# A change to a kernel

A Trainium2 kernel in raw Bass. Each change is traced through the code before it is run; then its result is given, and at the end why.

## The inputs

From the reference program:

~~~python
D_MODEL = 1024
BATCH = 1
SEQ = 512
DEPTH = 2
DEC_BATCH = 1
DEC_SEQ = 256
PAST_LEN = 128
GRID_W = 64
NORM_EPS = 1e-6
GLA_HEADS = 4
GLA_DK = 64
GLA_DV = 128
GLA_RANK = 16
GLA_GATE_NORM = 16.0
GLA_CHUNK = 64
FNET_GROUPS = 4
FNET_GW = 128
ATTN_HEADS = 8
KV_HEADS = 2
HEAD_DIM = 128
ROPE_THETA = 10000.0
Q_BLOCK = 128
FFN_HIDDEN = -(-8 * D_MODEL // (3 * 256)) * 256
AB_IN = 2 * GLA_HEADS * GLA_DK + 2 * GLA_HEADS * GLA_DV + 2 * GLA_RANK + FNET_GROUPS * FNET_GW
AB_OUT = GLA_HEADS * GLA_DV + FNET_GROUPS * FNET_GW
C_IN = (ATTN_HEADS + 2 * KV_HEADS) * HEAD_DIM
kernel_name = 'hybrid_gla_fnet_axial_gqa_encoder'
_drawn_inputs = setup_inputs
def setup_inputs(seed: int = 0) -> dict:
    key = jax.random.key(seed)
    ks = jax.random.split(key, 24)
    ne = (DEPTH + 1) // 2
    no = DEPTH // 2
    f32 = jnp.float32
    def nrm(k, shape, scale):
        return jax.random.normal(k, shape, f32) * scale
    def gain(k, shape):
        return 1.0 + 0.01 * jax.random.normal(k, shape, f32)
    return {
        'x_prompt': nrm(ks[0], (BATCH, SEQ, D_MODEL), 1.0),
        'x_sample': nrm(ks[1], (DEC_BATCH, DEC_SEQ, D_MODEL), 1.0),
        'ab_norm': gain(ks[2], (ne, D_MODEL)),
        'ab_w_in': nrm(ks[3], (ne, D_MODEL, AB_IN), D_MODEL ** -0.5),
        'gla_up_f': nrm(ks[4], (ne, GLA_RANK, GLA_HEADS * GLA_DK), GLA_RANK ** -0.5),
        'gla_bias_f': nrm(ks[5], (ne, GLA_HEADS * GLA_DK), 0.1),
        'gla_up_b': nrm(ks[6], (ne, GLA_RANK, GLA_HEADS * GLA_DK), GLA_RANK ** -0.5),
        'gla_bias_b': nrm(ks[7], (ne, GLA_HEADS * GLA_DK), 0.1),
        'gla_out_norm': gain(ks[8], (ne, GLA_DV)),
        'ab_w_out': nrm(ks[9], (ne, AB_OUT, D_MODEL), AB_OUT ** -0.5),
        'c_norm': gain(ks[10], (no, D_MODEL)),
        'c_w_in': nrm(ks[11], (no, D_MODEL, C_IN), D_MODEL ** -0.5),
        'c_q_norm': gain(ks[12], (no, HEAD_DIM)),
        'c_k_norm': gain(ks[13], (no, HEAD_DIM)),
        'c_w_out': nrm(ks[14], (no, ATTN_HEADS * HEAD_DIM, D_MODEL), (ATTN_HEADS * HEAD_DIM) ** -0.5),
        'ffn_norm': gain(ks[15], (DEPTH, D_MODEL)),
        'ffn_w_gate': nrm(ks[16], (DEPTH, D_MODEL, FFN_HIDDEN), D_MODEL ** -0.5),
        'ffn_w_up': nrm(ks[17], (DEPTH, D_MODEL, FFN_HIDDEN), D_MODEL ** -0.5),
        'ffn_w_down': nrm(ks[18], (DEPTH, FFN_HIDDEN, D_MODEL), FFN_HIDDEN ** -0.5),
    }
def setup_inputs(seed=0):
    import zlib
    import numpy as np
    out = dict(_drawn_inputs(seed))
    spreads = {}
    factors = {'ab_norm': 5.455,
     'gla_bias_f': 4.393,
     'gla_bias_b': 4.549,
     'gla_out_norm': 8.0,
     'c_norm': 8.0,
     'c_q_norm': 23.482,
     'c_k_norm': 8.0,
     'ffn_norm': 5.987}
    for name, (base, spread) in spreads.items():
        noise = np.random.default_rng([zlib.crc32(name.encode()), seed]).standard_normal(out[name].shape)
        drawn = base * np.exp(spread * noise) if base else spread * noise
        out[name] = __import__('jax').numpy.asarray(drawn.astype(out[name].dtype))
    for name, factor in factors.items():
        out[name] = (out[name] * factor).astype(out[name].dtype)
    return out
~~~

## The kernel

This version passes the check below. Parts that the changes do not touch are left out, as marked.

~~~python
from contextlib import ExitStack
import numpy as np
import concourse.bass as bass
import concourse.mybir as mybir
from concourse.alu_op_type import AluOpType as ALU
ACT = mybir.ActivationFunctionType
F32 = mybir.dt.float32
F32R = mybir.dt.float32r
AX = mybir.AxisListType
P = 128
D = 1024
KT = D // P
SEQ, DEC = 512, 256
TOK = SEQ + DEC
TT = TOK // P
HALF = TOK // 2
HT = TT // 2
EPS = 1e-6
HEADS, DK, DV, RANK, CHUNK = 4, 64, 128, 16, 64
NCH = TOK // CHUNK
GATE_NORM = 16.0
FG, FW = 4, 128
AH, KVH, HD = 8, 2, 128
FFN = 2816
FT = FFN // P
CHUNKS = (8, 8, 6)
assert sum(CHUNKS) == FT
ROPE_THETA, GRID_W = 10000.0, 64
SLOT = KT * P
C_Q, C_K, C_V = 0, HEADS * DK, 2 * HEADS * DK
C_R = C_V + HEADS * DV
C_L = C_R + HEADS * DV
C_F = C_L + 2 * RANK
# ... lines 34 to 42 stand in the diff
        SEGMENTS += [("c", len(C_UNITS)), ("c_out", KT)]
    for _c, _t in enumerate(CHUNKS):
        SEGMENTS += [(f"gate_up{_l}{_c}", 2 * _t), (f"down{_l}{_c}", KT)]
SEGMENTS += [("store", KT)]
BASE, _n = {}, 0
for _name, _k in SEGMENTS:
    BASE[_name] = _n
    _n += _k
N_WEIGHTS = BASE["store"] - KT
FNET_END = BASE["ab_out"]
CHAIN = {"ab": 0, "o": 1, "ffn0": 1 + HEADS, "c": 2 + HEADS, "qk": 3 + HEADS, "ffn1": 3 + HEADS + len(QK)}
COL = {"ab": 0, "ffn0": KT, "c": 2 * KT, "ffn1": 3 * KT, "out": 4 * KT, "qn": 4 * KT + 1, "kn": 4 * KT + 2,
       "bias": 4 * KT + 3, "eps": 4 * KT + 7}
N_COL = 4 * KT + 8
SEQS = ((0, SEQ // CHUNK), (SEQ // CHUNK, NCH))
STATES = ([(c, c + 1, c == a) for a, b in SEQS for c in range(a, b - 1)],
          [(c, c - 1, c == b - 1) for a, b in SEQS for c in range(b - 1, a, -1)])
NS = len(STATES[0])
FIRSTS = ({a for a, _ in SEQS}, {b - 1 for _, b in SEQS})
STEPS, ITEMS, LAST_STEP = [], [], []
for _h in range(AH):
    for _s, _len in ((0, SEQ), (SEQ, DEC)):
        for _q in range(_len // P):
            STEPS.append((len(ITEMS), _h, _s, _len, _q))
        ITEMS.append((_h, _s, _len))
        LAST_STEP.append(len(STEPS) - 1)
HEAD_STEPS = len(STEPS) // AH
PLAN = {}
def _put(slot, *event):
    PLAN.setdefault(slot, []).append(event)
UNIT_OF = [n for n, _, _ in QK]
LAG = 3
for _i, (_n, _kind, _j) in enumerate(QK):
    _at = 8 * (_n + 1)
    if _kind == "q":
        for _r in range(HEAD_STEPS):
# ... lines 79 to 86 stand in the diff
        for _r in range(HEAD_STEPS):
            _put(_at + 11 + _r, "scores", _j * HEAD_STEPS + _r)
            _put(_at + 12 + _r, "softmax", _j * HEAD_STEPS + _r)
    _put(_at + 2, "sums", _i)
# ... lines 91 to 97 stand in the diff
    return n + 1 - max(0, min(n + 1, FNET_END) - BASE["fnet"])
def trunk_kernel(nc, x_prompt, x_sample, ab_w_in, ab_w_out, c_w_in, c_w_out, w_gate, w_up, w_down,
                 columns, up_pad, tables, rope, dft, y_prompt, y_sample):
    ctx = ExitStack()
    with ctx:
        place = [-(-nc.sbuf_base // 32) * 32]
        def at(name, shape, offset, dt=F32):
            return nc.alloc_sbuf_tensor_at(name, [P, *shape], dt, offset=offset)
        def fresh(nbytes):
            place[0] += -(-nbytes // 32) * 32
            return place[0] - -(-nbytes // 32) * 32
        KB3 = TOK * 4
        x = at("x", [KT, TOK], fresh(KT * KB3))
        A = fresh(2 * KT * KB3)
        B = fresh(2 * KT * KB3)
        Dreg = fresh(32768)
        Treg = fresh(6 * KB3)
# ... lines 115 to 117 left out
        rstd = at("rstd", [2, HALF], fresh(KB3))
        sumsq = at("sumsq", [TOK], fresh(KB3))
# ... lines 120 to 125 left out
        q_scale = at("q_scale", [AH, TT], fresh(AH * TT * 4))
# ... lines 127 to 132 left out
        pairA = at("pair_a", [KT, 2, TOK], A, F32R)
        pairB = at("pair_b", [KT, 2, TOK], B, F32R)
        T = [at(f"t{j}", [TOK], Treg + j * KB3) for j in range(6)]
        x_tok = at("x_tok", [TT, D], B)
        y_tok = at("y_tok", [TT, D], A)
        gcum = at("gcum", [4, TOK], B)
        q_ab = at("q_ab", [2, TOK], B + 4 * KB3)
        k_ab = at("k_ab", [2, TOK], B + 6 * KB3)
        v_ab = at("v_ab", [TT, HEADS * DV], B + 8 * KB3)
        r_ab = at("r_ab", [4, TOK], B + 12 * KB3)
        f_ab = at("f_ab", [FG, TOK], Dreg)
        o_ab = at("o_ab", [HEADS, TOK], Dreg + 4 * KB3)
        reset = at("reset", [2, TOK], Dreg + 8 * KB3)
        ranks = T[0]
        qpad = at("qpad", [HEADS, TOK], A)
        kin = at("kin", [2, TOK], A + 4 * KB3)
        kintok = at("kintok", [2, TT, 2, P], A + 6 * KB3)
        state = at("state", [NCH, 2, P], A + 10 * KB3)
        fpair = at("fpair", [2, 2, TOK], Dreg + 4 * KB3, F32R)
        wave = at("wave", [2, FG, TT, 2 * FW], A, F32R)
        kpair = at("kpair", [KVH, 2, TOK], Dreg, F32R)
        v_c = at("v_c", [TT, KVH * HD], Dreg + 4 * KB3)
# ... lines 155 to 161 stand in the diff
            return unit_ps[:, n % 2, :, 0:HALF]
        def two(ap):
            return ap.rearrange("p (a b) -> p a b", a=2)
        def sem(name):
            return ctx.enter_context(nc.semaphore(name))
        x_landed = [sem(f"x_landed{j}") for j in range(2)]
        tables_landed = sem("tables_landed")
        rope_landed = sem("rope_landed")
        weights_landed = [sem(f"weights_landed{j}") for j in range(2)]
        hi_split, lo_split = sem("hi_split"), sem("lo_split")
        unit_done, unit_read = sem("unit_done"), sem("unit_read")
        h_hi, h_lo = sem("h_hi"), sem("h_lo")
        sq_ready, sq_summed, sum_zeroed = sem("sq_ready"), sem("sq_summed"), sem("sum_zeroed")
        colsum_done, root_done, inv_done = sem("colsum_done"), sem("root_done"), sem("inv_done")
        bc_done, bc_read = sem("bc_done"), sem("bc_read")
        const_ready = sem("const_ready")
        half_done, half_read, q_scaled = sem("half_done"), sem("half_read"), sem("q_scaled")
# ... lines 179 to 199 left out
        pT_done, pT_read, pv_done, pv_hi, pv_lo = (sem("pT_done"), sem("pT_read"), sem("pv_done"), sem("pv_hi"),
                                                   sem("pv_lo"))
# ... lines 202 to 217 left out
        def _(sp):
            sp.dma_start(x_tok[:, 0:SEQ // P, :], x_prompt.rearrange("(m p) d -> p m d", p=P)).then_inc(x_landed[0], 16)
            sp.dma_start(x_tok[:, SEQ // P:, :], x_sample.rearrange("(m p) d -> p m d", p=P)).then_inc(x_landed[1], 16)
            def weights(w, src, kt, slot=None):
                s = w % 2 if slot is None else slot
                if slot is not None or w >= 2:
                    sp.wait_ge(lo_split, w - 1)
                sp.dma_start(raw[:, s, 0:kt, :], src.rearrange("(k p) n -> p k n", p=P)).then_inc(weights_landed[s], 16)
            def columns_of(w0, mat, count, kt):
                with sp.Fori(0, count // 2) as i:
                    for s in range(2):
                        weights(w0 + s + 2 * i, mat[:, bass.ds((2 * i + s) * P, P)], kt, slot=(w0 + s) % 2)
            for n, (_, _, c) in enumerate(AB_UNITS):
                weights(n, ab_w_in[:, c:c + P], KT)
            for j in range(6):
                w = BASE["fnet"] - KT + j
                sp.wait_ge(lo_split, w - 1)
                sp.dma_start(raw[:, w % 2, :, :], dft[j].rearrange("p (k n) -> p k n", k=KT)).then_inc(
                    weights_landed[w % 2], 16)
# ... lines 237 to 245 stand in the diff
                    with sp.Fori(0, tiles) as i:
                        for s, mat in enumerate((w_gate, w_up)):
                            weights(w0 + s + 2 * i, mat[layer][:, bass.ds((first + i) * P, P)], KT, slot=(w0 + s) % 2)
                    columns_of(BASE[f"down{layer}{c}"] - KT, w_down[layer][first * P:(first + tiles) * P, :], KT, tiles)
                    first += tiles
            for n in range(KT):
                sp.wait_ge(unit_read, reads(BASE["store"] + n))
                sl = slice(n * P, (n + 1) * P)
                sp.dma_start(y_prompt[:, sl].rearrange("(m p) d -> p m d", p=P),
                             y_tok[:, 0:SEQ // P, sl]).then_inc(y_stored, 16)
                sp.dma_start(y_sample[:, sl].rearrange("(m p) d -> p m d", p=P),
                             y_tok[:, SEQ // P:, sl]).then_inc(y_stored, 16)
            sp.wait_ge(y_stored, 32 * KT)
        @block.tensor
        def _(pe):
            def product3(out, w_hi, w_lo, m_hi, m_lo, start, stop):
                pe.matmul(out, w_hi, m_hi, start=start, stop=False)
                pe.matmul(out, w_hi, m_lo, start=False, stop=False)
                return pe.matmul(out, w_lo, m_hi, start=False, stop=stop)
            def linear(n, slot, pair, kt, waits, middle=None):
                pe.wait_ge(lo_split, n - KT + 1)
                pe.wait_ge(unit_read, waits[2])
                pe.wait_ge(waits[0], waits[1] - 1)
                for k in range(kt):
                    if k == kt - 1:
                        pe.wait_ge(waits[0], waits[1])
                    for h in range(2):
                        last = product3(unit_ps[:, slot, h, 0:HALF], whi[:, slot, k, :], wlo[:, slot, k, :],
                                        pair[:, k, 0, h * HALF:(h + 1) * HALF], pair[:, k, 1, h * HALF:(h + 1) * HALF],
                                        k == 0, k == kt - 1)
                last.then_inc(unit_done, 1)
# ... lines 277 to 308 left out
            for n in range(KT):
                if n >= 2:
                    pe.wait_ge(unit_read, reads(n - 2))
# ... lines 312 to 315 left out
            for j, (kind, _, _) in enumerate(AB_UNITS):
                n = BASE["ab"] + j
                waits = (h_lo, KT, reads(n - 2))
                if kind == "v":
                    linear_tokens(n, pairA, waits)
                else:
                    linear(n, n % 2, pairA, KT, waits)
                if j == 0:
                    trunk_norm(CHAIN["ab"], 0)
                if j in (2, 3):
                    pe.wait_ge(unit_read, reads(BASE["ab"]))
                    pe.wait_ge(bc_read, 1)
                    for t in range(2):
# ... lines 329 to 331 left out
                        for h in range(2):
                            last = pe.matmul(misc_ps[:, 2 * t + h, 0:HALF], upw[0:2 * RANK, dt, :],
                                             ranks[0:2 * RANK, h * HALF:(h + 1) * HALF], start=True, stop=True)
                        last.then_inc(z_done, 1)
            for d in range(2):
                for t in range(2):
# ... lines 338 to 341 left out
                    elif t == 1:
# ... lines 343 to 350 left out
                for i, (c, _, _) in enumerate(STATES[d]):
# ... lines 352 to 424 left out
            for g in range(FG):
                pe.wait_ge(mixed_lo, HEADS + g + 1)
                for k in range(4):
                    part, m = k // 2, SEQ // P + k % 2
# ... lines 429 to 435 left out
            def out_projection(seg, pair, ready, count, kt):
                n0 = BASE[seg]
                with pe.Fori(0, KT // 2) as i:
                    for s in range(2):
                        linear(n0 + s + 2 * i, (n0 + s) % 2, pair, kt, (ready, count, reads(n0 + s - 2) + 2 * i))
            def ffn(layer, g, r, pair, acts):
                done = FT * layer
                for c, tiles in enumerate(CHUNKS):
                    n0 = BASE[f"gate_up{layer}{c}"]
                    def gate_up(i, between=None):
                        for s in range(2):
                            linear(n0 + s + 2 * i, (n0 + s) % 2, pair, KT,
                                   (h_lo, KT * (r + 1), reads(n0 + s - 2) + 2 * i))
# ... lines 449 to 453 left out
                    done += tiles
                    out_projection(f"down{layer}{c}", acts, act_lo, done, tiles)
            out_projection("ab_out", pairB, mixed_lo, HEADS + 2 * FG, KT)
            ffn(0, CHAIN["ffn0"], 1, pairA, pairB)
            def head_sums(i):
                pe.wait_ge(qk_sq, i + 1)
                bank = 3 if QK[i][1] == "q" else 0
# ... lines 461 to 466 left out
            def turn(i, half):
                pe.wait_ge(qk_gain, i + 1)
                pe.wait_ge(root_done, CHAIN["qk"] + i + 1)
                if QK[i][1] == "q" and half:
                    pe.wait_ge(rot_read, 2 * i + 1)
                bank = 0 if QK[i][1] == "k" and half else 3
                pe.matmul(misc_ps[:, bank, 0:HALF], rot, T[2 + i % 2][:, half * HALF:(half + 1) * HALF],
                          start=True, stop=True).then_inc(rot_done, 1)
            def attention_scores(j):
                _, h, s0, ln, qt = STEPS[j]
# ... lines 477 to 479 left out
                q = slice(s0 + qt * P, s0 + (qt + 1) * P)
                kv = h // (AH // KVH)
                last = product3(misc_ps[:, j % 2, 0:ln], pairB[:, h, 0, q], pairB[:, h, 1, q],
                                kpair[:, kv, 0, s0:s0 + ln], kpair[:, kv, 1, s0:s0 + ln], True, True)
                last.then_inc(s_done, 1)
            def flip(j):
                ln = STEPS[j][3]
                pe.wait_ge(s_norm, j + 1)
                if j >= 2:
                    pe.wait_ge(pT_read, j - 1)
                for m in range(ln // P):
                    last = pe.transpose(flip_bank(j)[:, m * P:(m + 1) * P], probs[j % 3][:, m * P:(m + 1) * P], ident)
                last.then_inc(pT_done, 1)
            def values(a):
                h, s0, ln = ITEMS[a]
                kv = h // (AH // KVH)
                pe.wait_ge(pT_read, LAST_STEP[a] + 1)
                if a:
# ... lines 498 to 504 stand in the diff
                    if what == "sums":
                        head_sums(i)
                    elif what == "turn":
                        if QK[i][1] == "k" and not half[0]:
                            broadcast(CHAIN["qk"] + i)
                        turn(i, *half)
                    elif what == "scores":
                        attention_scores(i)
                    elif what == "flip":
                        flip(i)
                    elif what == "values":
                        values(i)
            pe.wait_ge(unit_read, reads(BASE["c"] - 1))
            for j, (kind, _, _) in enumerate(C_UNITS):
                n = BASE["c"] + j
                pe.wait_ge(lo_split, n - KT + 1)
                for slot in range(8):
                    half = slot // 4
                    if j and slot == 0:
                        pe.wait_ge(half_read, j)
                    if j and slot == 4:
                        pe.wait_ge(unit_read, reads(n - 1))
                    if kind == "v":
                        for q in range(6 * slot, 6 * slot + 6):
                            m, k = q // KT, q % KT
                            last = product3(unit_ps[:, 0, half, (m % HT) * P:(m % HT + 1) * P],
# ... lines 531 to 542 stand in the diff
                        trunk_norm(CHAIN["c"], 2)
                    between(8 * j + slot)
# ... lines 545 to 551 stand in the diff
                pe.wait_ge(unit_read, max(reads(n - 2), reads(BASE["store"] - KT + f)))
                for m in range(TT):
                    last = pe.transpose(unit_ps[:, n % 2, m // HT, (m % HT) * P:(m % HT + 1) * P],
                                        x[:, f, m * P:(m + 1) * P], ident)
                last.then_inc(unit_done, 1)
        @block.scalar
        def _(act):
            act.dma_start(tab[:, :, :], tables.rearrange("p (a b) -> p a b", a=4)).then_inc(tables_landed, 16)
            act.dma_start(cols[:, :], columns).then_inc(tables_landed, 16)
            act.dma_start(upw[0:2 * RANK, :, :], up_pad.rearrange("p (a b) -> p a b", a=4)).then_inc(tables_landed, 16)
            def split_hi(w, slot=None, turn=None):
                s = w % 2 if slot is None else slot
                act.wait_ge(weights_landed[s], 16 * ((w // 2 if turn is None else turn) + 1))
                if slot is not None or w >= 2:
                    act.wait_ge(unit_done, w - 2 + KT + 1)
                act.activation(whi[:, s, :, :], raw[:, s, :, :], ACT.Copy).then_inc(hi_split, 1)
            def ahead(n):
                if n - KT + 2 < N_WEIGHTS:
# ... lines 570 to 588 left out
            for f in range(KT):
                finish(f, reads(f), 0, "ab", pairA, f)
            root_of(CHAIN["ab"], D)
            for j, (kind, k, _) in enumerate(AB_UNITS):
# ... lines 593 to 605 left out
                if kind == "r":
                    act.wait_ge(unit_read, reads(n))
                    act.activation(r_ab[:, k, :], r_ab[:, k, :], ACT.Silu).then_inc(r_silu, 1)
            act.wait_ge(pad_zeroed, 4)
            for d in range(2):
                for t in range(2):
# ... lines 612 to 619 left out
                    end = slice(CHUNK - 1, TOK, CHUNK) if d == 0 else slice(0, TOK, CHUNK)
                    act.activation(dec[:, dt, :], gcum[:, dt, end], ACT.Exp, scale=1.0 / GATE_NORM).then_inc(decay_ready, 1)
                for t in range(2):
                    act.wait_ge(kT_done, 2 * d + t + 1)
                    for b in range(2):
                        for e in range(2):
                            rows = slice(e * CHUNK, (e + 1) * CHUNK)
                            last = act.activation(kintok[rows, t, b * HT:(b + 1) * HT, e, :],
                                                  misc_ps[rows, b, 0:HALF].rearrange("p (m k) -> p m k", m=HT), ACT.Copy)
# ... lines 629 to 636 left out
            for h in range(HEADS):
# ... lines 638 to 640 left out
                act.activation(pairB[:, h, 0, :], T[4][:, :], ACT.Copy).then_inc(mixed_hi, 1)
# ... lines 642 to 656 left out
            for part, (s0, ln) in enumerate(((0, SEQ), (SEQ, DEC))):
                if part:
                    ahead(BASE["fnet"] + 5)
                for g in range(FG):
                    token_product(act, part, g)
                    act.activation(pairB[:, HEADS + g, 0, s0:s0 + ln], misc_ps[:, g, 0:ln], ACT.Copy).then_inc(mixed_hi, 1)
            def out_projection(seg, r=None, gain=None, pair=None):
                n0 = BASE[seg]
                if seg == "down12":
                    for s in range(KT - 2):
                        ahead(n0 + s)
                    return
                with act.Fori(0, KT // 2) as i:
                    for s in range(2):
                        ahead_loop(n0, s, i)
                        if r is not None:
                            finish(KT * r + s + 2 * i, reads(n0 + s) + 2 * i, r, gain, pair, s + 2 * i)
            def ffn(layer, g, acts, nxt):
                root_of(g, D)
                done = FT * layer
                for c, tiles in enumerate(CHUNKS):
                    n0 = BASE[f"gate_up{layer}{c}"]
                    with act.Fori(0, tiles) as i:
                        ahead_loop(n0, 0, i)
                        act.wait_ge(unit_read, reads(n0) + 2 * i)
                        act.activation(T[0][:, :], T[0][:, :], ACT.Silu).then_inc(silu_done, 1)
                        ahead_loop(n0, 1, i)
                        act.wait_ge(prod_done, done + 1 + i)
                        act.activation(acts[:, i, 0, :], T[1][:, :], ACT.Copy).then_inc(act_hi, 1)
                    done += tiles
                    out_projection(f"down{layer}{c}", *(nxt if c == 2 and nxt else ()))
            out_projection("ab_out", 1, "ffn0", pairA)
            ffn(0, CHAIN["ffn0"], pairB, (2, "c", pairA))
            def head_evacuate(i, n):
# ... lines 691 to 696 left out
                col = COL["qn" if QK[i][1] == "q" else "kn"]
                act.activation(T[2 + i % 2][:, :], T[0][:, :], ACT.Copy, scale=cols[:, col:col + 1]).then_inc(qk_gain, 1)
            def head_root(i):
                g = CHAIN["qk"] + i
                bank = 3 if QK[i][1] == "q" else 0
                act.wait_ge(colsum_done, g + 1)
                act.wait_ge(inv_done, g - 1)
                act.activation(root[:, g % 2, :], misc_ps[:, bank, 0:2 * TT:2], ACT.Sqrt, scale=1.0 / HD,
                               bias=cols[:, COL["eps"]:COL["eps"] + 1]).then_inc(root_done, 1)
            def head_hi(i):
                if QK[i][1] == "k":
                    act.wait_ge(bc_read, broadcasts(CHAIN["qk"] + i))
                else:
                    act.wait_ge(qk_sum, i + 1)
                pair = kpair[:, QK[i][2]] if QK[i][1] == "k" else pairB[:, QK[i][2]]
                act.activation(pair[:, 0, :], T[4][:, :], ACT.Copy).then_inc(qk_hi, 1)
            def exponentials(j):
                _, h, s0, ln, qt = STEPS[j]
                act.wait_ge(s_neg, j + 1)
                if j >= 3:
                    act.wait_ge(pT_done, j - 2)
                act.activation(probs[j % 3][:, 0:ln], misc_ps[:, j % 2, 0:ln], ACT.Exp,
                               scale=q_scale[:, h, s0 // P + qt:s0 // P + qt + 1], bias=negmax[:, j % 2, 1:2],
                               accum_out=expsum[:, j % 2, 0:1]).then_inc(s_exp, 1)
# ... lines 721 to 729 stand in the diff
                act.wait_ge(pv_done, a + 1)
                act.activation(pairB[:, h, 0, s0:s0 + ln], values_bank[:, 0:ln], ACT.Copy).then_inc(pv_hi, 1)
            root_of(CHAIN["c"], D)
            for slot in range(SLOTS):
                j = slot // 8 - 1
                if slot % 8 == 0 and 0 <= j < len(C_UNITS):
                    ahead(BASE["c"] + j)
                    if j in UNIT_OF:
                        act.wait_ge(unit_read, reads(BASE["c"] + j))
                        head_evacuate(UNIT_OF.index(j), BASE["c"] + j)
                for what, i, *half in PLAN.get(slot, ()):
                    if what == "sums":
                        head_root(i)
                    elif what == "split":
                        head_hi(i)
                    elif what == "scores":
                        exponentials(i)
                    elif what == "flip":
                        flipped(i)
                    elif what == "values":
                        result_hi(i)
            out_projection("c_out", 3, "ffn1", pairA)
            ffn(1, CHAIN["ffn1"], pairB, None)
        @block.vector
        def _(dve):
# ... lines 755 to 776 left out
            def trunk_norm(g):
# ... lines 778 to 781 left out
                dve.tensor_copy(rstd[:, :, :], misc_ps[:, 1:3, 0:HALF]).then_inc(bc_read, 1)
                dve.wait_ge(bc_read, broadcasts(g))
            def token_major(n, out):
                for h in range(2):
                    last = dve.tensor_tensor(out[:, h * HT:(h + 1) * HT, :],
                                             unit_ps[:, n % 2, h, 0:HALF].rearrange("p (m e) -> p m e", m=HT),
# ... lines 788 to 792 left out
            dve.memset(reset[:, 0, 0:TOK:CHUNK], 0.0).then_inc(reset_ready, 1)
            dve.memset(reset[:, 1, CHUNK - 1:TOK:CHUNK], 0.0).then_inc(reset_ready, 1)
# ... lines 795 to 797 left out
            for f in range(KT):
                dve.wait_ge(unit_done, f + 1)
                dve.tensor_copy(two(x[:, f, :]), ups(f)).then_inc(unit_read, 1)
                if f:
                    gain_lo(f - 1, "ab", pairA, f - 1)
            gain_lo(KT - 1, "ab", pairA, KT - 1)
            trunk_norm(CHAIN["ab"])
            dve.wait_ge(reset_ready, 3)
            for j, (kind, k, _) in enumerate(AB_UNITS):
                n = BASE["ab"] + j
                dve.wait_ge(unit_done, n + 1)
                if kind == "l":
                    dve.tensor_tensor(two(ranks[0:2 * RANK, :]), ups(n)[0:2 * RANK], rstd[0:2 * RANK], ALU.mult).then_inc(unit_read, 1)
                elif kind == "q":
                    dve.scalar_tensor_tensor(two(q_ab[:, k, :]), ups(n), DK ** -0.5, rstd[:, :, :], ALU.mult,
                                             ALU.mult).then_inc(unit_read, 1)
                elif kind == "v":
                    token_major(n, v_ab[:, :, k * DV:(k + 1) * DV])
                else:
                    out = {"k": k_ab, "r": r_ab, "f": f_ab}[kind]
                    dve.tensor_tensor(two(out[:, k, :]), ups(n), rstd[:, :, :], ALU.mult).then_inc(unit_read, 1)
                ahead(n)
                if j in (2, 3):
                    d = j - 2
                    for dt in (2 * d, 2 * d + 1):
                        dve.wait_ge(z_done, dt + 1)
                        bank = 2 * (dt % 2)
                        dve.tensor_scalar(two(gcum[:, dt, :]), misc_ps[:, bank:bank + 2, 0:HALF],
                                          cols[:, COL["bias"] + dt:COL["bias"] + dt + 1], None, ALU.add).then_inc(z_read, 1)
                    for dt in (2 * d, 2 * d + 1):
# ... lines 828 to 834 left out
                        dve.tensor_tensor_scan(gcum[:, dt, ::step], reset[:, d, ::step], T[5][:, ::step], 0.0, ALU.mult,
                                               ALU.add).then_inc(gate_summed, 1)
            added = 0
            dve.wait_ge(pad_zeroed, 4)
            for d in range(2):
# ... lines 840 to 849 left out
                for i, (c, nxt, first) in enumerate(STATES[d]):
# ... lines 851 to 853 left out
                    if not first:
                        dve.wait_ge(state_sum, NS * d + i)
                        dve.tensor_tensor(T[5][:, 0:2 * P].rearrange("p (t e) -> p t e", t=2), kv, state[:, c, :, :],
                                          ALU.add).then_inc(kv_added, 1)
# ... lines 858 to 869 left out
                for m in range(TT):
# ... lines 871 to 877 left out
                    else:
                        dve.wait_ge(o_read, TT)
                        dve.tensor_tensor(o, out, o, ALU.add).then_inc(o_read, 1)
# ... lines 881 to 883 left out
            for h in range(HEADS):
# ... lines 885 to 890 left out
                dve.tensor_tensor(two(T[5][:, :]), two(o_ab[:, h, :]), misc_ps[:, 1:3, 0:HALF], ALU.mult).then_inc(bc_read, 1)
# ... lines 892 to 897 left out
                dve.tensor_tensor(pairB[:, h, 1, :], T[4][:, :], pairB[:, h, 0, :].bitcast(F32), ALU.subtract).then_inc(mixed_lo, 1)
# ... lines 899 to 913 left out
            for part, (s0, ln) in enumerate(((0, SEQ), (SEQ, DEC))):
                if part:
                    ahead(BASE["fnet"] + 5)
                for g in range(FG):
                    dve.wait_ge(mixed_hi, HEADS + FG * part + g + 1)
                    dve.tensor_tensor(pairB[:, HEADS + g, 1, s0:s0 + ln], misc_ps[:, g, 0:ln],
                                      pairB[:, HEADS + g, 0, s0:s0 + ln].bitcast(F32), ALU.subtract).then_inc(mixed_lo, 1)
            def out_projection(seg, r=None, gain=None, pair=None):
                n0 = BASE[seg]
                dve.wait_ge(unit_read, reads(n0 - 1))
                def add(n, slot, tile):
                    dve.wait_ge(unit_done, n + 1)
                    dve.tensor_tensor(two(x[:, tile, :]), unit_ps[:, slot, :, 0:HALF], two(x[:, tile, :]),
                                      ALU.add).then_inc(unit_read, 1)
                if seg == "down12":
                    for s in range(KT):
                        add(n0 + s, (n0 + s) % 2, s)
                        ahead(n0 + s)
                    return
                with dve.Fori(0, KT // 2) as i:
                    for s in range(2):
                        add(n0 + s + 2 * i, (n0 + s) % 2, s + 2 * i)
                        ahead_loop(n0, s, i)
                        if r is not None:
                            gain_lo(KT * r + s + 2 * i, gain, pair, s + 2 * i)
            def ffn(layer, g, nxt):
                trunk_norm(g)
                done = FT * layer
                for c, tiles in enumerate(CHUNKS):
                    n0 = BASE[f"gate_up{layer}{c}"]
                    def gate_up(i, earlier=True):
                        dve.wait_ge(unit_done, n0 + 1 + 2 * i)
                        if earlier:
                            dve.wait_ge(prod_done, done + i)
                        dve.tensor_tensor(two(T[0][:, :]), ups(n0), rstd[:, :, :], ALU.mult).then_inc(unit_read, 1)
                        ahead_loop(n0, 0, i)
                        dve.wait_ge(unit_done, n0 + 2 + 2 * i)
                        if earlier:
                            dve.wait_ge(act_lo, done + i)
                        dve.tensor_tensor(two(T[1][:, :]), ups(n0 + 1), rstd[:, :, :], ALU.mult).then_inc(unit_read, 1)
                        ahead_loop(n0, 1, i)
                    gate_up(0, done > 0)
                    with dve.Fori(1, tiles) as i:
                        gate_up(i)
                    done += tiles
                    out_projection(f"down{layer}{c}", *(nxt if c == 2 and nxt else ()))
            out_projection("ab_out", 1, "ffn0", pairA)
            ffn(0, CHAIN["ffn0"], (2, "c", pairA))
            def evacuate_half(j, half):
                n, (kind, k, _) = BASE["c"] + j, C_UNITS[j]
                ps = unit_ps[:, 0, half, 0:HALF]
                dve.wait_ge(unit_done if half else half_done, n + 1 if half else j + 1)
                if kind == "v":
# ... lines 967 to 972 stand in the diff
                    done = dve.tensor_tensor(T[0][:, half * HALF:(half + 1) * HALF], ps, rstd[:, half, :], ALU.mult)
                done.then_inc(unit_read if half else half_read, 1)
            def head_inverse(i):
                g = CHAIN["qk"] + i
                if QK[i][1] == "k":
                    inverse(g)
                    return
                dve.wait_ge(root_done, g + 1)
                dve.reciprocal(q_scale[:, QK[i][2], :], root[:, g % 2, :]).then_inc(inv_done, 1)
                dve.wait_ge(inv_done, g + 1)
                dve.tensor_scalar(q_scale[:, QK[i][2], :], q_scale[:, QK[i][2], :], HD ** -0.5, None,
                                  ALU.mult).then_inc(q_scaled, 1)
            def turned(i, half):
                tokens = slice(half * HALF, (half + 1) * HALF)
                bank = 0 if QK[i][1] == "k" and half else 3
                dve.wait_ge(rot_done, 2 * i + half + 1)
                dve.tensor_tensor(T[1][:, tokens], misc_ps[:, bank, 0:HALF], ropes[:, 1, tokens], ALU.mult).then_inc(rot_read, 1)
                if QK[i][1] == "k" and half:
                    dve.wait_ge(qk_sum, i + 1)
                    dve.wait_ge(bc_done, broadcasts(CHAIN["qk"] + i))
                    dve.tensor_tensor(two(T[4][:, :]), two(T[4][:, :]), misc_ps[:, 1:3, 0:HALF], ALU.mult).then_inc(bc_read, 1)
            def largest(j):
                _, h, s0, ln, qt = STEPS[j]
# ... lines 996 to 998 left out
                dve.reduce_max(negmax[:, j % 2, 0:1], misc_ps[:, j % 2, 0:ln], AX.X).then_inc(s_max, 1)
                dve.wait_ge(s_max, j + 1)
                dve.tensor_scalar(negmax[:, j % 2, 1:2], negmax[:, j % 2, 0:1],
                                  q_scale[:, h, s0 // P + qt:s0 // P + qt + 1], -1.0, ALU.mult, ALU.mult).then_inc(s_neg, 1)
            def normalized(j):
                ln = STEPS[j][3]
# ... lines 1005 to 1007 left out
                dve.tensor_scalar(probs[j % 3][:, 0:ln], probs[j % 3][:, 0:ln], expsum[:, j % 2, 1:2], None,
                                  ALU.mult).then_inc(s_norm, 1)
            def result_lo(a):
                h, s0, ln = ITEMS[a]
                dve.wait_ge(pv_hi, a + 1)
                dve.tensor_tensor(pairB[:, h, 1, s0:s0 + ln], values_bank[:, 0:ln],
                                  pairB[:, h, 0, s0:s0 + ln].bitcast(F32), ALU.subtract).then_inc(pv_lo, 1)
            trunk_norm(CHAIN["c"])
            dve.wait_ge(rope_landed, 16)
            for slot in range(SLOTS):
                j = slot // 8
                if slot % 8 == 0 and 0 < j <= len(C_UNITS):
                    evacuate_half(j - 1, 1)
                    ahead(BASE["c"] + j - 1)
                elif slot % 8 == 4 and j < len(C_UNITS):
                    evacuate_half(j, 0)
                for what, i, *half in PLAN.get(slot, ()):
                    if what == "sums":
                        head_inverse(i)
                    elif what == "turn":
                        turned(i, *half)
                    elif what == "scores":
                        largest(i)
                    elif what == "softmax":
                        normalized(i)
                    elif what == "result":
                        result_lo(i)
            out_projection("c_out", 3, "ffn1", pairA)
            ffn(1, CHAIN["ffn1"], None)
            for f in range(KT):
                n = BASE["store"] + f
                dve.wait_ge(unit_done, n + 1)
                for h in range(2):
                    last = dve.tensor_copy(y_tok[:, h * HT:(h + 1) * HT, f * P:(f + 1) * P],
                                           unit_ps[:, n % 2, h, 0:HALF].rearrange("p (m e) -> p m e", m=HT))
                last.then_inc(unit_read, 1)
        @block.gpsimd
        def _(pool):
            def sum_squares(f):
                pool.wait_ge(sq_ready, f + 1)
                pool.tensor_tensor(sumsq[:, :], sumsq[:, :], T[2][:, :], ALU.add).then_inc(sq_summed, 1)
# ... lines 1049 to 1073 left out
            def ffn(layer):
                done = FT * layer
                for c, tiles in enumerate(CHUNKS):
                    n0 = BASE[f"gate_up{layer}{c}"]
                    with pool.Fori(0, tiles) as i:
                        pool.wait_ge(silu_done, done + 1 + i)
                        pool.wait_ge(unit_read, reads(n0 + 1) + 2 * i)
                        pool.tensor_tensor(T[1][:, :], T[0][:, :], T[1][:, :], ALU.mult).then_inc(prod_done, 1)
                        pool.wait_ge(act_hi, done + 1 + i)
                        pool.tensor_tensor(pairB[:, i, 1, :], T[1][:, :], pairB[:, i, 0, :].bitcast(F32),
                                           ALU.subtract).then_inc(act_lo, 1)
                    done += tiles
            squares(1, CHAIN["ab"])
            ffn(0)
            squares(2, CHAIN["ffn0"])
            pool.wait_ge(h_lo, KT * 3)
            pool.dma_start(ropes[:, :, :], rope.rearrange("p (a t) -> p a t", a=2)).then_inc(rope_landed, 16)
            pool.wait_ge(rope_landed, 16)
            for i, (_, kind, k) in enumerate(QK):
                pair = kpair[:, k] if kind == "k" else pairB[:, k]
                pool.wait_ge(qk_gain, i + 1)
                if i:
                    pool.wait_ge(qk_lo, i)
                pool.tensor_tensor(T[4][:, :], T[2 + i % 2][:, :], ropes[:, 0, :], ALU.mult).then_inc(qk_cos, 1)
                pool.wait_ge(qk_cos, i + 1)
                pool.wait_ge(rot_read, 2 * i + 2)
# ... lines 1100 to 1106 stand in the diff
    ident = np.eye(P)
    i = np.arange(P)
    same = (i[:, None] // CHUNK) == (i[None, :] // CHUNK)
    forward = same & (i[:, None] <= i[None, :])
    backward = same & (i[:, None] >= i[None, :])
    rot = np.zeros((P, P))
    q = HD // 4
    for half in (0, HD // 2):
        for k in range(q):
            rot[half + q + k, half + k] = -1.0
            rot[half + k, half + q + k] = 1.0
    return np.concatenate([ident, forward, backward, rot], axis=1).astype(np.float32)
def _rope():
    half = HD // 2
    inv = (np.float32(ROPE_THETA) ** (-np.arange(0, half, 2, dtype=np.float32) / np.float32(half))).astype(np.float32)
    t = np.concatenate([np.arange(SEQ), np.arange(DEC)])
    out = []
    for fn in (np.cos, np.sin):
        rows = []
        for d in range(HD):
            pos = (t // GRID_W if d < half else t % GRID_W).astype(np.float32)
            rows.append(fn(pos * inv[d % (half // 2)]))
        out.append(np.stack(rows))
    return np.concatenate(out, axis=1).astype(np.float32)
def _dft():
# ... lines 1132 to 1136 left out
    c, s = cs(SEQ)
    both = (np.concatenate([c, -s]) / np.sqrt(SEQ * FW)).reshape(8, P, SEQ)
# ... lines 1139 to 1141 left out
    both = (np.concatenate([c, -s]) / np.sqrt(DEC * FW)).reshape(4, P, DEC)
    out[5] = np.concatenate(list(both), axis=1)
    return out.astype(np.float32)
def kernel(x_prompt, x_sample, ab_norm, ab_w_in, gla_up_f, gla_bias_f, gla_up_b, gla_bias_b, gla_out_norm, ab_w_out,
           c_norm, c_w_in, c_q_norm, c_k_norm, c_w_out, ffn_norm, ffn_w_gate, ffn_w_up, ffn_w_down):
# ... lines 1147 to 1157 left out
    arrays = {
        "in_x_prompt": np.asarray(x_prompt)[0], "in_x_sample": np.asarray(x_sample)[0],
        "in_ab_w_in": np.asarray(ab_w_in)[0], "in_ab_w_out": np.asarray(ab_w_out)[0],
        "in_c_w_in": np.asarray(c_w_in)[0], "in_c_w_out": np.asarray(c_w_out)[0],
# ... lines 1162 to 1167 left out
    args = [nc.dram_tensor(k, v.shape, mybir.dt.from_np(v.dtype), kind="ExternalInput").ap() for k, v in arrays.items()]
    for name, n in (("out_prompt", SEQ), ("out_sample", DEC)):
        args.append(nc.dram_tensor(name, (n, D), F32, kind="ExternalOutput").ap())
# ... lines 1171 to 1173 left out
~~~

## The check

Each version is built for the chip and then run in the instruction-level simulator with its race detector on. The run must end, and the outputs must be finite and agree with the reference within bounds. A version can fail by a data race, a semaphore race, a deadlock, NaN or inf, wrong values, a read of memory that it has not written, or a refusal by the build. The simulator fills memory that was never written with NaN and refuses most reads of bytes that still belong to an earlier tile. The race detector takes semaphore waits and drains, with what follows from them, as order. Queue order serves between TensorE's matmuls and transposes, except in the row-tile case below; on another engine it does not order a compute instruction's write after an earlier compute instruction's read, whatever the distance. It also counts as data races, when nothing orders them, two engines on one PSUM bank and 32-partition quadrant, reads included; two matmuls from different row tiles of one tiling mode into one bank and quadrant; and two Pool instructions in which different Q7 cores both read or both write the same 16 partitions, the cores being counted from each operand's start partition. A wait on an engine's compute instruction covers its earlier compute instructions. Most reads of SBUF or PSUM bytes last written under another tensor's name are refused, padding included.

## Change 1, to the kernel above

~~~diff
--- before.py
+++ after.py
@@ -34,9 +34,10 @@
 AB_UNITS = ([("l", 0, C_L)] + [("q", j, C_Q + P * j) for j in range(2)] + [("k", j, C_K + P * j) for j in range(2)]
             + [("v", j, C_V + P * j) for j in range(4)] + [("r", j, C_R + P * j) for j in range(4)]
             + [("f", j, C_F + P * j) for j in range(4)])
+EARLY_UNITS, EARLY_KT = 3, AH - 3
 C_UNITS = ([("k", j, (AH + j) * HD) for j in range(KVH)] + [("v", j, (AH + KVH + j) * HD) for j in range(KVH)]
-           + [("q", j, j * HD) for j in range(AH)])
-QK = [(n, kind, j) for n, (kind, j, _) in enumerate(C_UNITS) if kind != "v"]
+           + [("q", j, j * HD) for j in range(AH)] + [("o", j, j * P) for j in range(EARLY_UNITS)])
+QK = [(n, kind, j) for n, (kind, j, _) in enumerate(C_UNITS) if kind in "qk"]
 SEGMENTS = [("load", KT), ("ab", len(AB_UNITS)), ("fnet", 6), ("ab_out", KT)]
 for _l in range(2):
     if _l:
@@ -79,8 +80,8 @@
             _t = _j * HEAD_STEPS + _r
             _put(_at + 11 + _r + LAG, "flip", _t)
             if _t in LAST_STEP:
-                _put(_at + 12 + _r + LAG, "values", LAST_STEP.index(_t))
-                _put(_at + 13 + _r + LAG, "result", LAST_STEP.index(_t))
+                _put(_at + 13 + _r + LAG, "values", LAST_STEP.index(_t))
+                _put(_at + 14 + _r + LAG, "result", LAST_STEP.index(_t))
 for _i, (_n, _kind, _j) in enumerate(QK):
     _at = 8 * (_n + 1)
     if _kind == "q":
@@ -91,7 +92,7 @@
     _put(_at + (4 if _kind == "q" else 5), "turn", _i, 0)
     _put(_at + (6 if _kind == "q" else 5), "turn", _i, 1)
     _put(_at + 8, "split", _i)
-SLOTS = max(PLAN) + 1
+SLOTS = max(max(PLAN), 8 * len(C_UNITS)) + 1
 def broadcasts(g):
     return g + 1 if g < CHAIN["qk"] + KVH else CHAIN["qk"] + KVH + (g == CHAIN["ffn1"])
 def reads(n):
@@ -155,7 +156,8 @@
         ropes = at("ropes", [2, TOK], Dreg + 6 * KB3)
         probs = [T[5], sumsq, upw]
         probs = [probs[0][:, 0:SEQ], probs[1][:, 0:SEQ], probs[2][:, :, :].rearrange("p a b -> p (a b)")]
-        probsT = at("probs_t", [4, SEQ], Dreg + 8 * KB3)
+        probsT = [at("probs_t", [4, SEQ], Dreg + 8 * KB3),
+                  at("sample_t", [11, TOK], Treg + 5 * KB3)[:, 0:11:10, SEQ:TOK]]
         unit_ps = ctx.enter_context(nc.psum_tensor("unit_ps", [P, 2, 2, 512], F32))
         misc_ps = ctx.enter_context(nc.psum_tensor("misc_ps", [P, 4, 512], F32))
         def ups(n):
@@ -237,9 +239,14 @@
             columns_of(BASE["ab_out"] - KT, ab_w_out, KT, KT)
             for layer in range(2):
                 if layer:
-                    for n, (_, _, c) in enumerate(C_UNITS):
-                        weights(BASE["c"] - KT + n, c_w_in[:, c:c + P], KT)
-                    columns_of(BASE["c_out"] - KT, c_w_out, KT, KT)
+                    for n, (kind, _, c) in enumerate(C_UNITS):
+                        if kind == "o":
+                            weights(BASE["c"] - KT + n, c_w_out[0:EARLY_KT * P, c:c + P], EARLY_KT)
+                        else:
+                            weights(BASE["c"] - KT + n, c_w_in[:, c:c + P], KT)
+                    for n in range(KT):
+                        first = EARLY_KT if n < EARLY_UNITS else 0
+                        weights(BASE["c_out"] - KT + n, c_w_out[first * P:, n * P:(n + 1) * P], KT - first)
                 first = 0
                 for c, tiles in enumerate(CHUNKS):
                     w0 = BASE[f"gate_up{layer}{c}"] - KT
@@ -498,7 +505,7 @@
                     pe.wait_ge(pv_lo, a)
                 for m in range(ln // P):
                     last = pe.matmul(values_bank[:, 0:ln], v_c[:, s0 // P + m, kv * HD:(kv + 1) * HD],
-                                     probsT[:, m, 0:ln], start=m == 0, stop=m == ln // P - 1)
+                                     probsT[a % 2][:, m, 0:ln], start=m == 0, stop=m == ln // P - 1)
                 last.then_inc(pv_done, 1)
             def between(slot):
                 for what, i, *half in PLAN.get(slot, ()):
@@ -531,12 +538,16 @@
                                             pairA[:, k, 0, m * P:(m + 1) * P], pairA[:, k, 1, m * P:(m + 1) * P],
                                             whi[:, n % 2, k, :], wlo[:, n % 2, k, :], k == 0, k == KT - 1)
                     else:
-                        for k in (2 * (slot % 4), 2 * (slot % 4) + 1):
+                        kt = EARLY_KT if kind == "o" else KT
+                        moving = pairB if kind == "o" else pairA
+                        for k in range(kt * (slot % 4) // 4, kt * (slot % 4 + 1) // 4):
+                            if kind == "o":
+                                pe.wait_ge(pv_lo, 2 * (k + 1))
                             if j == 0:
                                 pe.wait_ge(h_lo, 2 * KT + k + 1)
                             tokens = slice(half * HALF, (half + 1) * HALF)
                             last = product3(unit_ps[:, 0, half, 0:HALF], whi[:, n % 2, k, :], wlo[:, n % 2, k, :],
-                                            pairA[:, k, 0, tokens], pairA[:, k, 1, tokens], k == 0, k == KT - 1)
+                                            moving[:, k, 0, tokens], moving[:, k, 1, tokens], k == 0, k == kt - 1)
                     if slot % 4 == 3:
                         last.then_inc(unit_done if half else half_done, 1)
                     if j == 0 and slot == 4:
@@ -545,7 +556,10 @@
             for slot in range(8 * len(C_UNITS), SLOTS):
                 between(slot)
             pe.wait_ge(pv_lo, len(ITEMS))
-            out_projection("c_out", pairB, pv_lo, len(ITEMS), KT)
+            for j in range(KT):
+                n = BASE["c_out"] + j
+                first = EARLY_KT if j < EARLY_UNITS else 0
+                linear(n, n % 2, pairB[:, first:, :, :], KT - first, (pv_lo, len(ITEMS), reads(n - 2 + (j == 0))))
             ffn(1, CHAIN["ffn1"], 3, pairA, pairB)
             for f in range(KT):
                 n = BASE["store"] + f
@@ -721,9 +735,9 @@
             def flipped(j):
                 a, _, _, ln, qt = STEPS[j]
                 act.wait_ge(pT_done, j + 1)
-                if a:
-                    act.wait_ge(pv_done, a)
-                act.activation(probsT[:, 0:ln // P, qt * P:(qt + 1) * P],
+                if a >= 2:
+                    act.wait_ge(pv_done, a - 1)
+                act.activation(probsT[a % 2][:, 0:ln // P, qt * P:(qt + 1) * P],
                                flip_bank(j)[:, 0:ln].rearrange("p (m q) -> p m q", q=P), ACT.Copy).then_inc(pT_read, 1)
             def result_hi(a):
                 h, s0, ln = ITEMS[a]
@@ -967,6 +981,9 @@
                     tiles = slice(half * HT, (half + 1) * HT)
                     done = dve.tensor_tensor(v_c[:, tiles, k * HD:(k + 1) * HD], ps.rearrange("p (m e) -> p m e", m=HT),
                                              inv_tok[:, tiles].unsqueeze(2).to_broadcast([P, HT, P]), ALU.mult)
+                elif kind == "o":
+                    done = dve.tensor_tensor(x[:, k, half * HALF:(half + 1) * HALF], ps,
+                                             x[:, k, half * HALF:(half + 1) * HALF], ALU.add)
                 else:
                     if not half and UNIT_OF.index(j):
                         dve.wait_ge(qk_gain, UNIT_OF.index(j))
@@ -1100,7 +1117,7 @@
                 pool.tensor_tensor(T[4][:, :], T[4][:, :], T[1][:, :], ALU.add).then_inc(qk_sum, 1)
                 pool.wait_ge(qk_hi, i + 1)
                 pool.tensor_tensor(pair[:, 1, :], T[4][:, :], pair[:, 0, :].bitcast(F32), ALU.subtract).then_inc(qk_lo, 1)
-            pool.wait_ge(pT_done, len(STEPS))
+            pool.wait_ge(pv_done, len(ITEMS))
             squares(3, CHAIN["c"])
             ffn(1)
 def _tables():
~~~

### Trace

1. Hunks in order.
 - `C_UNITS` gains three "o" units; `QK` keeps only the k and q kinds.
 - "values" and "result" move one slot later; `SLOTS` is at least 8·15+1.
 - `probsT` becomes two buffers, the second a strided view of `sample_t` over the T and sumsq regions.
 - SP loads `c_w_out` in split heights (5 rows of tiles early, then 3 for tiles 0..2 and 8 for the others).
 - PE `values` reads `probsT[a % 2]`.
 - PE unit loop: "o" multiplies `pairB`, with waits on `pv_lo`.
 - PE c_out becomes eight static `linear` calls.
 - ACT `flipped` waits on `pv_done` a-1.
 - DVE adds "o" units into `x`.
 - Pool waits on `pv_done` instead of `pT_done` before `squares(3, ...)`.

2. Numbering. Segments start at load 0, ab 8, fnet 25, ab_out 31, gate_up00 39, down00 55, then 63, 79, 87, 99 and c 107. With 15 units, c_out moves from 119 to 122 and gate_up10 to 130. Question: does the changed parity break slot choice? Printed uses are `(n0 + s) % 2`, `n % 2` and `w % 2`, and `KT` is 8, so weight and unit slots still match. `ahead_loop` is left out, so its turn arithmetic for an even base cannot be read here; no printed line assumes an odd base.

3. Slots. The last q unit is n=11, so `_at` = 96. Steps r=0..5 score at 107..112 and flip at 110..115; values come at 115 and 117, results at 116 and 118. `SLOTS` = max(118, 120)+1 = 121. DVE slot 120 has j=15 and runs `evacuate_half(14, 1)`; ACT slot 120 has j=14 and runs `ahead(121)`. PE runs 0..119 in the units, then `between(120)`. No trailing unit is dropped.

4. Early product. For kt=5, `range(kt * (slot % 4) // 4, ...)` gives {0}, {1}, {2}, {3,4}: all five tiles once, none empty, so `last` is always set. For kt=8 it gives the old pairs. Start at k=0 and stop at k=4 hold. Head k owns items 2k and 2k+1, so `pe.wait_ge(pv_lo, 2 * (k + 1))` covers both token ranges. For k=4 the count is 10: head 4 is unit 8, `_at` = 72, and its last result is at slot 94. PE first needs it at slot 99. DVE's half-0 evacuation for this unit is at slot 100, after that result. No cycle. `pv_lo` follows `pv_hi`, so the ACT-written high halves are ordered too.

5. PSUM for "o": bank half 0 is written after `half_read` j and half 1 after `unit_read` of the preceding unit. DVE waits on `half_done` j+1 or `unit_done` n+1. While PE fills half 1, DVE reads half 0, a different bank. Both increments remain on the shared `done.then_inc` line, so counts stay one per unit and half.

6. The `x` accumulation. Tiles 0..2 were last written by DVE in layer 0 and read by ACT's `finish`; DVE's normalization of c waits on a chain that runs through ACT's root after those reads. The later addition rereads `x` on the same engine, so queue order is not enough. `dve.wait_ge(unit_read, reads(n0 - 1))` waits for unit 121's half 1, which covers the earlier half-0 writes as well. No read of the partial `x` comes before the c_out additions, and `finish` waits for `unit_read` of c_out. This closes.

7. Weights. Early loads take `c_w_out[0:640]`, later loads rows 640 onward as 3 tiles, and `pairB[:, first:, :, :]` starts at head 5, so weight tile 0 meets head 5. Columns j·128 match output tile j. `split_hi` converts all 8 tiles of the slot; tiles beyond kt hold older `raw` data under the same name and are not multiplied. Unit 122's weights are split by `ahead(120)` at DVE slot 112 and unit 123's by `ahead(121)` at slot 120, before PE needs them. SP's order is still w ascending with `lo_split` at w-1.

8. c_out banks. Unit 122 uses slot 0, last used by unit 121, also slot 0 because all c units use it. `reads(n - 2 + (j == 0))` gives reads(121): correct. Unit 123 uses slot 1 and waits reads(121), with `pv_lo` at 16 already waited. Should the flip or value banks lie there (their lines are left out), every flip was read before `values` passed `pT_read`, and every value before `pv_lo` 16. Units 124 on wait for the unit two before.

9. Second buffer address. `sample_t` starts at Treg+5·KB3, KB3 = 3072. Row 0 columns 512..767 are the tail of T[5]. Row 10 lies at Treg+15·KB3. Treg is 6·KB3; the allocations in lines 115 to 117 are left out. If they are raw, whi and wlo at 8192 bytes each, they take 24576 = 8·KB3, rstd is at 14·KB3 and sumsq at 15·KB3, so row 10 is exactly sumsq and 11 rows end with it. `probs` uses only columns 0..511 of both, so tails are free of it. Rows 1..9 are never accessed.

10. Buffer contents. Odd items have ln=256: two m rows of 256 columns, exactly the view. `flipped` writes [P,2,128] at qt 0 and 1, all under `sample_t`; `values` waits `pT_read` for both. Even items use the 4×512 buffer. Strided slots are ordinary element steps (7680 elements, within 16 bits), partitions come from dim 0, and ACT writing and PE reading SBUF are legal.

11. Reuse. Item a overwrites what item a-2 read: `pv_done` ≥ a-1 covers it. Example a=2 waits for 1; a=15 waits for 14. Relative slots: values of an even item at 19 precede flip r=5 in the plan list of slot 19. ACT's flipped r=4 at slot 18 writes the other buffer and needs only the previous odd item, finished at relative slot 13. No mutual wait.

12. First write of the sumsq tail follows ACT's root for c, which waits for PE's column sum; T[5]'s layer 0 uses are behind the same chain. At the end, Pool's `squares(3, ...)` would overwrite sumsq while PE may read sample data. `pool.wait_ge(pv_done, len(ITEMS))` now covers all value matmuls and, through `pT_read`, the ACT copies; PE's flips of `probs` precede it. The zeroing line itself is left out, but `sum_zeroed` exists and the prior `probs` use of sumsq already demanded it.

13. Weighing. No printed line yields a race, cycle or wrong index. The riskiest new access is `sample_t` in the sumsq tail against Pool's next sums, closed by the `pv_done` wait; the residual risks are the unseen addresses and the even base in `ahead_loop`. The forecast is a pass.

Verdict before the run: it passes the check (chance of passing: 83 in 100).

### Result

The version passed the check.

## Why change 1 passed

A near version failed with a data race:

~~~text
PsumBankConflict: PSUM bank conflict (core 0): DVE READ(unit_ps) and the earlier PE WRITE(unit_ps) both use PSUM bank 1, partitions 0-31, and nothing orders them: the earlier instruction is PE instruction #6708 and engine DVE is only synchronized with PE instructions through #6690.
Prior Instruction I-5412 :  PE Matmult out=[dt.float32@unit_ps_set+512:[[2048, 128], [1, 384]]] in=[dt.float32r@pair_b_67_set+11136:[[12288, 128], [1, 384]], dt.float32r@w_lo_52_set+256:[[2048, 128], [1, 128]]] start_tensor_calc=False stop_tensor_calc=True tile_size=(128, 128) tile_position=(0, 0)  update:S[unit_done]++1
[cut]
~~~

From that version to this one:

~~~diff
--- before.py
+++ after.py
@@ -560,5 +560,5 @@
                 n = BASE["c_out"] + j
                 first = EARLY_KT if j < EARLY_UNITS else 0
-                linear(n, n % 2, pairB[:, first:, :, :], KT - first, (pv_lo, len(ITEMS), reads(n - 2)))
+                linear(n, n % 2, pairB[:, first:, :, :], KT - first, (pv_lo, len(ITEMS), reads(n - 2 + (j == 0))))
             ffn(1, CHAIN["ffn1"], 3, pairA, pairB)
             for f in range(KT):
~~~

One place where it can break, as a near version shows, is the hand-over at the end of the early units. Unit 121, the last "o" unit, uses `unit_ps` slot 0, as all c units do, and unit 122, the first of `c_out`, uses `n % 2` = 0, the same two banks. Here `reads(n - 2 + (j == 0))` makes PE wait for reads(121) = 116 before unit 122, so DVE has read unit 121 out.

The near version waited for reads(120) = 115, which PE had already met inside unit 121. Its message names PE #6708, which carries the `unit_done` increment, with DVE ordered only through #6690. A three-tile unit has 3·2·3 = 18 matmuls, so #6690 is likely the last of unit 121 and #6708 the last of unit 122. The DVE read is then likely `evacuate_half(14, 1)`, on bank 1.

The wait `pv_lo` 16 does not cover that read: DVE does the last result at slot 118 and this evacuation at slot 120. It does cover half 0, read at slot 116. In the kernel before the change, the last evacuation came before the last result, so `pv_lo` covered it; besides, `c_out` then began at unit 119, in slot 1, and unit 120, the first in slot 0, waited for reads(118), the last c unit. The PSUM page and the check both forbid two engines on one bank and quadrant without order.

The trace in hindsight. The forecast was right. Step 8 decided it: it saw that units 121 and 122 share slot 0 and that `reads(n - 2 + (j == 0))` gives reads(121). The near version's message confirms that this wait is needed. Step 13 ranked the `sumsq` tail as the riskiest access; no failing run tests that one. Step 9 rested on a guess at the left-out allocations, steps 2 and 7 on the unprinted bodies of `ahead_loop` and `ahead`, and step 12 on the unprinted zeroing line. The pass settles these for the simulator's check; for the chip they are not run.

To carry over. When new units that all use one PSUM slot are placed before a loop alternating two slots, check that the first alternating unit waits for the read of the unit just before it. Check also whether an older wait that covered that read, here `pv_lo`, still comes after it.
